# A change to a kernel

A Trainium2 kernel in raw Bass. Each change is traced through the code before it is run; then its result is given, and at the end why.

## The inputs

From the reference program:

~~~python
D_MODEL = 1024
BATCH = 1
SEQ = 256
DEPTH = 1
POOL_WIDTH = D_MODEL // 2
POOL_WINDOWS = (2, 4, 8, 16)
POOL_GROUPS = len(POOL_WINDOWS)
POOL_GROUP_DIM = POOL_WIDTH // POOL_GROUPS
HEAD_DIM = 64
ATTN_WIDTH = D_MODEL - POOL_WIDTH
ATTN_HEADS = ATTN_WIDTH // HEAD_DIM
MIX_WIDTH = POOL_WIDTH + ATTN_WIDTH
MOBA_BLOCK = 256
MOBA_TOPK = 3
Q_CHUNK = 128
ROPE_THETA = 10000.0
MEM_LEN = 256
XATTN_HEADS = 4
XATTN_HEAD_DIM = D_MODEL // XATTN_HEADS
D_FF = 2816
CONV_WIDTH = 3
EPS = 1e-6
GRID_W = 64
CTX_LEN = 256
N_HEADS = 6
QK_NOPE_DIM = 128
QK_ROPE_DIM = 64
V_HEAD_DIM = 128
Q_LORA_RANK = 384
KV_LORA_RANK = 256
MLA_WIDTH = N_HEADS * V_HEAD_DIM
FOURIER_GROUPS = 4
FOURIER_GROUP_DIM = 64
FOURIER_WIDTH = FOURIER_GROUPS * FOURIER_GROUP_DIM
MIX_WIDTH_2 = MLA_WIDTH + FOURIER_WIDTH
IN_PROJ_WIDTH = FOURIER_WIDTH + Q_LORA_RANK + KV_LORA_RANK + QK_ROPE_DIM
ROPE_BASE = 10000.0
Q_BLOCK = 128
N_EXPERTS = 32
TOP_K = 4
D_FF_2 = 1024
SWIGLU_LIMIT = 7.0
RMS_EPS = 1e-6
def setup_inputs(seed=0):
    out = dict(first_inputs(seed))
    for name, value in second_inputs(seed + 1).items():
        if name != "x":
            out[name + "_2"] = value
    return out
def setup_inputs(seed=0):
    import zlib
    import numpy as np
    out = dict(_drawn_inputs(seed))
    spreads = {}
    factors = {'q_norm_g': 2.785,
     'norm_xattn_g': 3.32,
     'xq_norm_g': 3.2,
     'conv_b': 4.195,
     'b_mod_2': 2.775,
     'norm_attn_pre_2': 3.139,
     'norm_attn_post_2': 3.244,
     'norm_ffn_post_2': 5.172,
     'norm_q_lat_2': 7.01,
     'norm_kv_lat_2': 5.187,
     'b_router_2': 3.148,
     'b_gate_2': 8.0,
     'b_up_2': 8.0,
     'b_down_2': 8.0}
    for name, (base, spread) in spreads.items():
        noise = np.random.default_rng([zlib.crc32(name.encode()), seed]).standard_normal(out[name].shape)
        drawn = base * np.exp(spread * noise) if base else spread * noise
        out[name] = __import__('jax').numpy.asarray(drawn.astype(out[name].dtype))
    for name, factor in factors.items():
        out[name] = (out[name] * factor).astype(out[name].dtype)
    return out
~~~

## The kernel

This version passes the check below. Parts that the changes do not touch are left out, as marked.

~~~python
import concourse.bass as bass
import numpy as np
from concourse import mybir
from contextlib import ExitStack
D, T, P = 1024, 256, 128
DC = D // P
RING = 12
TILES = 16
HEADS, HEAD = 8, 64
XHEADS, XHEAD = 4, 256
FF = 2816
FF_CHUNKS = FF // P
LHEADS, NOPE, ROPE, VDIM = 6, 128, 64, 128
QLAT, KVLAT, FOUR = 384, 256, 256
EXPERTS, TOPK = 32, 4
# ... lines 16 to 19 left out
EXTRA_MAX = T * TOPK // (SLOTS + 1)
# ... lines 21 to 137 left out
def build_program(nc, input_in, mem_in, ctx_in, front_w, gate_w, up_w, down_w, table_in,
# ... lines 139 to 144 left out
    with stack:
# ... lines 146 to 174 left out
        ones = sb("ones", [P, P])
        extra_e = sb("extra_e", [P, 16], I32)
        n_extra = sb("n_extra", [P, 1], I32)
        top_i = sb("top_i", [P, 2, 8], U32)
# ... lines 179 to 184 left out
        choice = sb("choice", [P, 2, TOPK, EXPERTS])
# ... lines 186 to 197 left out
        mod_n = [BIG[:, i:i + 2, :].rearrange("p a n -> p (a n)") for i in (12, 14, 12)]
        first_up = BIG[:, 14:16, :]
        QL = M[:, 0:3, :]
        KVL = M[:, 3:7, :].rearrange("p (c t) n -> p c (t n)", c=2)
        UF = KX[:, 0:2, :]
        KR = KX[:, 2:4, :].rearrange("p t n -> p (t n)")
        QR = KX[:, 4:7, :]
        QN = CT[:, 0:6, :]
        KN = BIG[:, 0:12, :].rearrange("p (h t) n -> p h (t n)", h=LHEADS)
        V2 = BIG[:, 12:24, :].rearrange("p (t a) n -> p t (a n)", t=4)
        DFT = VX[:, :, :]
        cosN = [DFT[:, t, :] for t in range(2)]
        sinN = [DFT[:, 2 + t, :] for t in range(2)]
        cos_sin_c = DFT[:, 4, :]
        four_w = DFT[:, 5, :].rearrange("p (c d) -> p c d", c=2)
        cos2, sin2 = DFT[:, 6, :], DFT[:, 7, :]
        MIX2 = PR[:, :, :].rearrange("p a (b n) -> p (a b) n", n=T)
        RTOK = CT[:, :, :].rearrange("p (t a) n -> p t (a n)", t=2)
        XTOK = X[:, :, :].rearrange("p (t a) n -> p t (a n)", t=2)
        UTOK = H[:, :, :].rearrange("p (t a) n -> p t (a n)", t=2)
        flat = lambda s, i, n=2: s[:, i:i + n, :].rearrange("p a n -> p (a n)")
        mix_gain, out_gain = flat(MIX2, 4, 4), flat(HOLD, 0, 4)
        junk = [flat(MIX2, 0), flat(MIX2, 2)]
        YT = [flat(SQ, 0, 4), flat(SQ, 4, 4)]
        XS = MIX2[:, 0:4, :].rearrange("p a (b s) -> p (a b) s", s=2 * SLOTS)
        expert_act = [flat(MIX2, 4), flat(MIX2, 6)]
        gate_n, up_n = flat(SQ, 0), flat(SQ, 2)
        gate_f, up_f = gate_n, up_n
        down_n = flat(SQ, 4)
        b_down = par[:, PARAM_N - T:PARAM_N]
        table_e = flat(MIX2, 6).rearrange("p (i e) -> p i e", i=16)
        GT, GT_last = SQ[:, 7, :], CT[:, 0, :]
        gates_t = choice[:, :, :, :].rearrange("p t k e -> p (t k e)")
        logits_e = SQ[:, 0, :]
        PICKG = SQ[:, 6, :].rearrange("p (t s) -> p t s", t=2)
        spent = iter(range(SPENT_N))
        def reused(n):
            at = next(spent)
            for _ in range(n - 1):
                next(spent)
            return tab[:, at:at + n]
        router_w_at, router_g_at = reused(T), reused(T)
        router_w = router_w_at.rearrange("p (c e) -> p c e", c=DC)
        router_g = router_g_at.rearrange("p (c e) -> p c e", c=DC)
        b_gate = router_w_at.rearrange("p (e c) -> p e c", c=DC)
        b_up = router_g_at.rearrange("p (e c) -> p e c", c=DC)
        logits = reused(64).rearrange("p (t e) -> p t e", t=2)
        router_b = reused(32)
        spare = router_b
        ff_second_read = tab[:, 2 * T + 96:2 * T + 96 + 512]
        PICK = reused(T).rearrange("p (t s) -> p t s", t=2)
        picked = reused(64).rearrange("p (t e) -> p t e", t=2)
        rank = reused(64).rearrange("p (t e) -> p t e", t=2)
        counts, blocks_e, blocks_sum = reused(32), reused(32), reused(32)
        extra_f, extra_base = reused(16), reused(16)
        top_v = reused(16).rearrange("p (t k) -> p t k", t=2)
        top_f = reused(16).rearrange("p (t k) -> p t k", t=2)
        gates = ctx_rstd[:, 164:228].rearrange("p (t e) -> p t e", t=2)
        top_x = ctx_rstd[:, 228:244].rearrange("p (t k) -> p t k", t=2)
        extra_rank = ctx_rstd[:, 244:246]
        shift_e, shift_wide, shift_row = ctx_rstd[:, 160:161], ctx_rstd[:, 0:128], ctx_rstd[:, 128:160]
        stash = [flat(s, i, DC) for s, i in ((HOLD, 0), (M, 0), (VX, 0), (KX, 0), (BIG, 0), (PT, 0),
                                             (BIG, DC), (BIG, 2 * DC))]
        late_slab = stash[3:7]
        single_slab = [flat(H, 0, DC), flat(MIX, 0, DC), flat(CT, 0, DC)]
        mod_w = [flat(s, 0, DC) for s in (M, KX, PT)]
        first_mod_w = [flat(s, 0, DC) for s in (VX, KX, VX, KX, VX, H)] + [flat(BIG, DC, DC), flat(H, 0, DC)]
        def mod_home(n):
            if n < DC:
                return first_mod_w[n], 1 - n % 2, n // 2 + 1
            i = (n - DC) % 3
            return mod_w[i], i, (n - DC) // 3 + 1 + (DC // 2 if i < 2 else 0)
        mod_sum = [[flat(HOLD, 0, DC), flat(CT, 0, DC)], [flat(MIX2, 0, DC)], [flat(BIG, 2 * DC, DC)]]
        wide_gate_n, wide_gate_f = flat(M, 0, 4), flat(M, 4, 4)
        wide_up_n, wide_up_f = flat(VX, 0, 4), flat(VX, 4, 4)
        wide_sig, wide_act = wide_gate_n, wide_gate_f
        wide_down_n = wide_up_n
        bank = [stack.enter_context(nc.psum_tensor(f"bank{i}", [P, 512], F32)) for i in range(8)]
        total = bank[0:4]
        bank_gate, bank_up, bank_down, bank_turn = bank[4:8]
# ... lines 278 to 285 stand in the diff
        cross_bank = bank[4:8]
        chunk_here = [sem(f"chunk_here{i}") for i in range(RING)]
        expert_here = [sem(f"expert_here{i}") for i in range(RING)]
        refill_here = [sem(f"first_refill_here{i}") for i in range(2)]
        product_done = sem("product_done")
        evacuated = [sem(f"evacuated{i}") for i in range(4)]
        stash_here = [sem(f"stash_here{i}") for i in range(STASH)]
        single_here = [sem(f"single_here{i}") for i in range(len(SINGLES))]
        late_here = [sem(f"late_here{i}") for i in range(len(LATE))]
        s_in = {n: sem(f"loaded_{n}") for n in
                ("x0", "x1", "par", "mem", "ctx", "tab", "pool", "dft", "moe_tables", "moe_bias", "wr",
                 "mix_gain", "out_gain")}
        s_sq = sem("squares_ready")
        s_wide_sq = sem("wide_squares_ready")
        s_sum = sem("squares_added")
        s_add = sem("squares_step")
        s_mod = sem("modulation_step")
        mod_here = [sem(f"modulation_here{i}") for i in range(3)]
        s_quarter = sem("quarter_sums_ready")
        s_merge = sem("quarters_merged")
        s_row_of = sem("condition_rows_ready")
        s_q_root = sem("cross_query_roots")
        s_ff_gained = sem("first_up_input_ready")
        s_x_gained = sem("first_input_ready")
        first_here = [sem(f"first_quarter_chunk_here{i}") for i in range(2)]
        s_f_sum = sem("ff_input_summed")
        s_f_root = sem("ff_input_root")
        s_ff_first = sem("first_up_scaled")
        s_h = sem("normed_ready")
        s_wide_h = sem("wide_normed_ready")
        s_rs = sem("times_rstd_ready")
        s_mod_h = sem("modulated_ready")
        s_res = sem("residual_ready")
        s_act = sem("act_step")
        s_dve = sem("dve_step")
        s_root = sem("root_ready")
        s_soft = sem("probs_ready")
        s_exp = sem("exp_ready")
        s_max = sem("scores_ready")
        s_scored = sem("latent_scores_done")
        s_cross_scored = sem("cross_scores_done")
        s_rot = sem("rotated_ready")
        s_pooled = sem("pooled_ready")
        s_halves = sem("halves_exchanged")
        s_silu_c = sem("silu_c_ready")
        s_ff_up = sem("ff_up_done")
        s_ff_base = sem("ff_conv_base")
        s_ff_conv = sem("ff_conv_done")
        s_ff_silu = sem("ff_silu_done")
        s_ff_tap = sem("ff_tap_done")
        s_xrank = sem("extra_rank_ready")
        s_ff_act = sem("ff_act_ready")
        s_ff_down = sem("ff_down_done")
        s_ff_sums = sem("ff_sums_done")
        s_ff_seven = sem("ff_seven_product_done")
        s_ff_read = sem("ff_seven_product_read")
        s_gate_v = sem("top_exp_ready")
        s_router = sem("router_step")
        s_picked = sem("slots_picked")
        s_weighted = sem("slots_weighted")
        s_gath = sem("tokens_gathered")
        s_xs = sem("tokens_ready")
        s_chunk = sem("expert_chunk_done")
        s_gate_n = sem("gate_read")
        s_gate_t = sem("gate_turned")
        s_gate_b = sem("gate_biased")
        s_gate_f = sem("gate_clamped")
        s_up_n = sem("up_read")
        s_up_t = sem("up_turned")
        s_up_b = sem("up_biased")
        s_up_f = sem("up_clamped")
        s_sig = sem("sigmoid_ready")
        s_ug = sem("up_times_gate")
        s_ea = sem("expert_act_ready")
        s_gt = sem("weights_turned")
        s_gtev = sem("weights_turned_ready")
        s_down_n = sem("down_read")
        s_comb = sem("outputs_summed")
        s_half_down = sem("last_down_half_done")
        s_half_n = sem("last_down_half_read")
# ... lines 366 to 385 left out
        s_lt = sem("logits_turned")
# ... lines 387 to 414 left out
        def bcast(ap, n):
            return ap.unsqueeze(2).broadcast_to([ap.shape[0], ap.shape[1], n])
# ... lines 417 to 691 left out
        def _(pe):
# ... lines 693 to 717 left out
            def keep_warm(n, idle=None):
                for _ in range(n):
                    pe.matmul((idle or bank[7])[:, 0:P], ones[:, :], ones[:, :], start=True, stop=True)
            def sum_squares(name, of, ready):
                o = begin(name)
                for k in range(DC):
                    ready(k)
                    mm = pe.matmul(o[:, 0:T], ones[:, :], of[:, k, :], start=(k == 0), stop=(k == DC - 1))
# ... lines 726 to 728 left out
            def sum_added(o, of, chunks, stage):
                summed(pe, stage)
                for k in range(chunks):
                    mm = pe.matmul(o[:, 0:T], ones[:, :], of[:, k, :], start=(k == 0), stop=(k == chunks - 1))
# ... lines 733 to 810 left out
            def head_sums(name, j, stage):
                o = begin(name)
                summed(pe, stage)
                end(pe.matmul(o[:, :], ones[:, :], SQ[:, 4 * j:4 * j + 4:2, :], start=True, stop=True))
# ... lines 815 to 877 left out
            def query_sums(j):
                summed(pe, f"xq{j}")
                o = begin(f"xqs{j}")
                for i in range(2):
                    for t in range(2):
                        mm = pe.matmul(o[:, 2 * i + t:2 * i + t + 1], SQ[:, 4 * j + 2 * i, t * P:(t + 1) * P],
                                       ones[:, 0:1], start=True, stop=True)
                end(mm)
            for j in range(4):
                if j:
                    quartered(f"xq{j}")
                else:
# ... lines 890 to 892 left out
                    for t in range(2):
                        for c in range(2):
                            mm = pe.matmul(o[:, t:t + 1], SQ[:, c, t * P:(t + 1) * P], ones[:, 0:1],
# ... lines 896 to 1000 left out
            for half in range(2):
# ... lines 1002 to 1007 left out
                if half == 0:
                    summed(pe, "f")
                    for c in range(2):
                        mm = pe.matmul(bank[4][:, 0:T], ones[:, :], SQ[:, c, :], start=(c == 0), stop=(c == 1))
# ... lines 1012 to 1051 left out
            end(pe.matmul(o[:, :], ones[:, :], SQ[:, 0:2, :], start=True, stop=True))
# ... lines 1053 to 1056 left out
            for c in range(3):
                mm = pe.matmul(o[:, 0:T], ones[:, :], SQ[:, 4 + c, :], start=(c == 0), stop=(c == 2))
# ... lines 1059 to 1157 left out
                if h + 2 < LHEADS:
                    latent_attend(h + 1)
            residual_rows(2)
            residual_rows(3)
            latent_attend(LHEADS - 1)
            read(pe, "fw")
            def mix_product(o, of, w, ks=range(4)):
                for k in ks:
                    mm = pe.matmul(o[:, :], of[:, k, :], w(k), start=(k == 0), stop=(k == 3))
                return mm
            def mix_tile(k_half, half):
                return lambda k: tile((FIRST_CHUNK["w2o"] + 2 * half + k_half) * TILES + 4 * k, 4)
            def mix_sum(w):
                return lambda k: w[:, k * 512:(k + 1) * 512]
            def mix_sums_here(n):
                pe.wait_ge(s_quarter, QUARTER_SUMS["mix_w"] + n)
            def turn_rows(t):
                for half in range(2):
                    pe.wait_ge(s_xnew, 2 * t + half + 1)
                    o = begin(f"yt{2 * t + half}")
                    for c in range(4):
                        at = (4 * half + c) * P
                        mm = pe.transpose(o[:, c * P:(c + 1) * P], XTOK[:, t, at:at + P], ident)
                    end(mm)
            def router_product(t):
                pe.wait_ge(s_rg, 1)
                for c in range(DC):
                    if c % 4 == 0:
                        read(pe, f"yt{2 * t + c // 4}")
                    q = c % 4
                    mm = pe.matmul(logits_of[t][32 * q:32 * (q + 1), :], router_g[:, c, :],
                                   YT[t][:, c * P:(c + 1) * P], start=(c < 4), stop=(c >= 4))
                mm.then_inc(s_lg, 1)
            def turn_logits(t):
                pe.wait_ge(s_lge, t + 1)
                pe.matmul(turned_of[t], logits_e[:, t * P:(t + 1) * P], const("fold"),
                          start=True, stop=True).then_inc(s_lt, 1)
            for k in range(4):
                read(pe, f"ao{k}")
            end(mix_product(begin("w2o0"), mix_of(0, 0), mix_tile(0, 0)))
            pe.wait_ge(s_in["wr"], 32)
            for c in range(DC):
                q = c % 4
                mm = pe.matmul(shift_at[32 * q:32 * (q + 1), :], router_w[:, c, :], mod[:, 3 * DC + c, :],
                               start=(c < 4), stop=(c >= 4))
            mm.then_inc(s_shift, 1)
            for k in range(4, LHEADS):
                read(pe, f"ao{k}")
            end(mix_product(begin("w2o1"), mix_of(1, 0), mix_tile(1, 0)))
            mix_sums_here(1)
            end(mix_product(begin("w2o2"), mix_s[0], mix_sum(mix_t1)))
            mix_sums_here(2)
            end(mix_product(begin("w2o3"), mix_s[1], mix_tile(0, 0)))
            pe.wait_ge(s_shift_w, 1)
            pe.matmul(shift_row_at, shift_wide, const("fold"), start=True, stop=True).then_inc(s_shift, 1)
            end(mix_product(begin("w2o4"), mix_s[3], mix_tile(1, 1)))
            mix_sums_here(3)
            end(mix_product(begin("w2o5"), mix_s[2], mix_tile(0, 1)))
            turn_rows(0)
            mix_sums_here(4)
            o = begin("w2o6")
            last = mix_of(1, 1), mix_sum(mix_t4)
            mix_product(o, *last, range(0, 2))
            router_product(0)
            mix_product(o, *last, range(2, 3))
            turn_logits(0)
            end(mix_product(o, *last, range(3, 4)))
            def gather_half(t, half):
                to = (bank_down, bank_turn)[half]
                for c in range(4):
                    at = (4 * half + c) * P
                    mm = pe.matmul(to[:, c * P:(c + 1) * P], XTOK[:, t, at:at + P], PICK[:, t, :],
                                   start=(t == 0 and c == 0), stop=(t == 1), skip_group_check=True)
                return mm
            keep_warm(8, slot_bank("gt"))
            turn_rows(1)
            pe.wait_ge(s_choice, 1)
            pe.matmul(rank_of_half[0], const("before"), picked[:, 0, :], start=True,
                      stop=True).then_inc(s_rk, 1)
            keep_warm(2, slot_bank("gt"))
# ... lines 1238 to 1248 stand in the diff
            pe.matmul(counts_at, ones[:, :], picked[:, 1, :], start=False, stop=True).then_inc(s_rk, 1)
            def turn_gates():
                pe.wait_ge(s_router, 2)
                o = begin("gt")
                for t in range(2):
                    for q in range(4):
                        mm = pe.matmul(o[32 * q:32 * (q + 1), t * P:(t + 1) * P], gates[:, t, :], ident,
                                       start=True, stop=True)
                end(mm)
            def sum_base():
                for name in ("w2o6", "yt2", "yt3", "gt"):
                    read(pe, name)
                pe.wait_ge(s_in["moe_tables"], 16)
                for part in range(2):
                    if part:
                        pe.wait_ge(s_base, 4)
                    for t in range(2):
                        for half in range(2):
                            q = 2 * half + part
                            of = slice(32 * q, 32 * (q + 1))
                            mm = pe.matmul(total[2 * t + half][:, part * T:(part + 1) * T],
                                           gates_t[of, t * P:(t + 1) * P], b_down[of, :],
                                           start=(part == 0), stop=True, skip_group_check=True)
                            if part == 0:
                                mm.then_inc(s_base, 1)
            def gather(g, bank_read):
                pe.wait_ge(s_picked, g + 1)
                for half, to in enumerate((bank_down, bank_gate)):
                    if half == 1:
                        bank_read()
                    for c in range(4):
                        for t in range(2):
                            at = (4 * half + c) * P
                            mm = pe.matmul(to[:, c * P:(c + 1) * P], XTOK[:, t, at:at + P],
                                           PICK[:, t, :], start=(t == 0), stop=(t == 1))
                    mm.then_inc(s_gath, 1)
            def in_ring(r, moved=None):
                slot = (r + FIRST_SLOT) % RING
                here = 16 * (r // RING + 1)
                if moved is None and r in (RING, RING + 2):
                    pe.wait_ge(refill_here[(r - RING) // 2], 16)
                elif moved is None and r in SINGLY:
                    pe.wait_ge(expert_here[slot + 1], 16)
                else:
                    pe.wait_ge(expert_here[slot - slot % 2], here if moved is None else moved + here)
                return ring[:, slot, :]
            def expert_product(to, tokens, chunks, first, turns):
                for c in chunks:
                    at = first + c
                    if turns is None and at in SINGLES:
                        pe.wait_ge(single_here[SINGLES.index(at)], 16)
                        weights = single_slab[SINGLES.index(at)]
                    elif turns is None and at in STASHED:
                        pe.wait_ge(stash_here[at - STASHED.start], 16)
                        weights = stash[at - STASHED.start]
                    elif turns is None and at in LATE:
                        pe.wait_ge(late_here[at - LATE.start], 16)
                        weights = late_slab[at - LATE.start]
                    elif turns is None:
                        weights = in_ring(ring_turn(at))
                    else:
                        weights = in_ring(at, turns * 16)
                    for i in range(2):
                        k = 2 * c + i
                        for half in range(2):
                            mm = pe.matmul(to[half * SLOTS:(half + 1) * SLOTS, :], tokens(k),
                                           weights[:, half * D + i * HALF:half * D + (i + 1) * HALF],
                                           start=(k == 0), stop=(k == DC - 1))
                    mm.then_inc(s_chunk, 1)
            def member(m):
                return lambda k: XS[:, k, m * SLOTS:(m + 1) * SLOTS]
            def activated(b):
                def operand(k):
                    at = (2 * (k % 4) + k // 4) * SLOTS
                    return expert_act[b][:, at:at + SLOTS]
                return operand
            def turn_blocks(of, done):
                for j in range(4):
                    mm = pe.transpose(bank_turn[:, j * P:(j + 1) * P], of[:, j * P:(j + 1) * P], ident)
                mm.then_inc(done, 1)
            def turn_weights():
                for t in range(2):
                    mm = pe.transpose(bank_gate[:, t * P:(t + 1) * P], PICKG[:, t, :], ident)
# ... lines 1332 to 1343 left out
            def last_down(half, chunks):
                to = (bank_up, bank_down)[half]
# ... lines 1346 to 1367 left out
            def expert(e, m, turns, first, next_pair, here=None, combined=None, later=False, base=False, final=False):
                if m == 0:
                    pe.wait_ge(s_xs, here * 2)
                expert_product(bank_gate, member(m), range(4), first, turns)
# ... lines 1372 to 1376 left out
                expert_product(bank_up, member(m), range(2), first + PART, turns)
# ... lines 1378 to 1382 left out
                expert_product(bank_up, member(m), range(2, 4), first + PART, turns)
# ... lines 1384 to 1408 left out
            for c in range(PART):
                pe.wait_ge(s_xs, c + 1)
                expert_product(bank_gate, member(0), range(c, c + 1), 0, None)
            expert_product(bank_up, member(0), range(2), PART, None)
            pe.wait_ge(s_gate_n, 1)
            turn_blocks(gate_n, s_gate_t)
            expert_product(bank_up, member(0), range(2, 4), PART, None)
# ... lines 1416 to 1438 left out
            def double_expert(e):
# ... lines 1440 to 1442 left out
                wide_product((bank_gate, bank_up), wide_tokens, first, None)
# ... lines 1444 to 1446 left out
                turn_wide(wide_gate_n, (bank_gate, bank_up), s_gate_t)
# ... lines 1448 to 1453 left out
                turn_wide(wide_up_n, (bank_turn, bank_up), s_up_t)
                combine(e)
                gather(pair_at + 1, lambda: pe.wait_ge(s_up_b, e + 1))
            def expert_after_double(e):
                first, pair_at = chunk_of(e), (e + 1) // 2
                pe.wait_ge(s_xs, 4 * pair_at + 4)
                expert_product(bank_gate, member(0), range(4), first, None)
                expert_product(bank_up, member(0), range(2), first + PART, None)
                pe.wait_ge(s_gate_n, e + 1)
                turn_blocks(gate_n, s_gate_t)
                expert_product(bank_up, member(0), range(2, 4), first + PART, None)
# ... lines 1465 to 1520 left out
            with pe.If(n > 0):
                with pe.Fori(0, n) as i:
# ... lines 1523 to 1527 left out
                    expert_product(bank_gate, member(0), range(4), EXPERT_CHUNKS - BESIDE, i)
                    expert_product(bank_up, member(0), range(2), EXPERT_CHUNKS - BESIDE + PART, i)
# ... lines 1530 to 1533 left out
                    expert_product(bank_up, member(0), range(2, 4), EXPERT_CHUNKS - BESIDE + PART, i)
# ... lines 1535 to 1537 left out
                    keep_warm(11, bank_up)
                    pe.wait_ge(s_ea, item + 1)
                    expert_product(bank_down, activated(0), range(4), EXPERT_CHUNKS - BESIDE + 2 * PART, i)
                    keep_warm(3, bank_up)
# ... lines 1542 to 1544 left out
        def _(act):
            n_act, n_sq = [0], [0]
            def step(ins):
                ins.then_inc(s_act, 1)
                n_act[0] += 1
                act.wait_ge(s_act, n_act[0])
# ... lines 1551 to 1857 left out
            def tokens(g, second=bank_gate):
# ... lines 1859 to 1872 left out
            def gate_and_up(item, gate_done, up_done, b, first=False):
# ... lines 1874 to 1876 left out
                act.activation(gate_n, bank_gate[:, :], ACT.Copy).then_inc(s_gate_n, 1)
# ... lines 1878 to 1882 left out
                act.activation(up_n, bank_up[:, :], ACT.Copy).then_inc(s_up_n, 1)
# ... lines 1884 to 1891 left out
            def double_expert(e):
                act.wait_ge(s_chunk, e * ITEM_CHUNKS)
                act.activation(wide_gate_n[:, 0:HALF], bank_gate[:, :], ACT.Copy)
                act.activation(wide_gate_n[:, HALF:D], bank_up[:, :], ACT.Copy).then_inc(s_gate_n, 1)
# ... lines 1896 to 1918 left out
            act.activation(down_n, bank_up[:, :], ACT.Copy).then_inc(s_down_n, 1)
# ... lines 1920 to 1944 left out
        def _(dve):
            n_dve, n_h, n_soft, n_rot = [0], [0], [0], [0]
            def step(ins, to=s_dve, n=n_dve):
                ins.then_inc(to, 1)
                n[0] += 1
                dve.wait_ge(to, n[0])
# ... lines 1951 to 1980 left out
            def taken(r, of):
                n = MOD_N // P
                return dve.tensor_tensor(mod[:, r * n:(r + 1) * n, :],
                                         of[:, :].rearrange("p (m v) -> p m v", v=32)[:, :, 0:2],
                                         bcast(param("b_mod", r * n, n), 2), ADD)
# ... lines 1986 to 2010 left out
            step(dve.memset(ones[:, :], 1.0))
# ... lines 2012 to 2412 left out
                    normalise(((0, 2 * T),), HEADS + XHEADS + unit, 2 * t + i)
            for h in range(0, LHEADS, 2):
                for t in range(2):
                    latent_max(h, t)
                    latent_normalise(h, t)
            for j in range(4):
                t, half = divmod(j, 2)
                full(dve, f"xt{j}")
                evac(dve, dve.tensor_copy(RTOK[:, t, half * HALF:(half + 1) * HALF],
                                          slot_bank(f"xt{j}")[:, :]), f"xt{j}")
            dve.wait_ge(s_in["wr"], 32)
            dve.tensor_tensor(router_g, router_w, bcast(gains[:, 3, :], EXPERTS), MUL).then_inc(s_rg, 1)
            E = EXPERTS
            iota = const("iota")
            n_router = [0]
            def mix_input_sums():
                at = QUARTER_SUMS["mix_in"]
                s1, s2, s3, s4 = mix_s
                for h in range(LHEADS):
                    read(dve, f"ao{h}")
                read(dve, "fw")
                dve.tensor_tensor(s1, mix_of(0, 1), mix_of(1, 1), ADD).then_inc(s_quarter, 1)
                dve.tensor_tensor(s3, mix_of(0, 0), mix_of(0, 1), SUB).then_inc(s_quarter, 1)
                dve.wait_ge(s_quarter, at + 1)
                dve.tensor_tensor(s2, s1, mix_of(0, 0), SUB).then_inc(s_quarter, 1)
                dve.wait_ge(s_quarter, at + 3)
                dve.tensor_tensor(s4, mix_of(1, 0), s2, SUB).then_inc(s_quarter, 1)
            mix_w = {}
            for k_half in range(2):
                for half in range(2):
                    mix_w[k_half, half] = mix_ring(k_half, half)
            def mix_here(k_half, half):
                _, slot, here = mix_w[k_half, half]
                dve.wait_ge(chunk_here[slot], here)
            def mix_weight_sum(n):
                at = QUARTER_SUMS["mix_w"]
                b00, b10, b01, b11 = [mix_w[k_half, half][0] for half in range(2) for k_half in range(2)]
                if n == 1:
                    mix_here(0, 0)
                    mix_here(0, 1)
                    dve.tensor_tensor(mix_t1, b01, b00, SUB).then_inc(s_quarter, 1)
                elif n == 2:
                    mix_here(1, 1)
                    full(dve, "w2o0")
                    dve.wait_ge(s_quarter, at + 1)
                    dve.tensor_tensor(b00, b11, mix_t1, SUB).then_inc(s_quarter, 1)
                elif n == 3:
                    dve.tensor_tensor(b01, b11, b01, SUB).then_inc(s_quarter, 1)
                else:
                    mix_here(1, 0)
                    full(dve, "w2o2")
                    dve.wait_ge(s_quarter, at + 2)
                    dve.tensor_tensor(mix_t4, b10, b00, SUB).then_inc(s_quarter, 1)
            def mix_gained(t, half, of):
                at = slice(half * HALF, (half + 1) * HALF)
                step(dve.tensor_tensor(XTOK[:, t, at], of, mix_gain[:, at], MUL))
            def rstd(at, root_done, t):
                dve.wait_ge(root_done, t + 1)
                return dve.reciprocal(stats[:, at:at + 1], stats[:, at:at + 1])
            def new_rows(t):
                step(rstd(74 + t, s_mix_root, t))
                for half in range(2):
                    at = slice(half * HALF, (half + 1) * HALF)
                    dve.scalar_tensor_tensor(out=XTOK[:, t, at], in0=XTOK[:, t, at],
                                             scalar=stats[:, 74 + t:75 + t], in1=RTOK[:, t, at],
                                             op0=MUL, op1=ADD).then_inc(s_xnew, 1)
            def rows_turned(t):
                for half in range(2):
                    name = f"yt{2 * t + half}"
                    full(dve, name)
                    evac(dve, dve.tensor_copy(YT[t][:, half * HALF:(half + 1) * HALF],
                                              slot_bank(name)[:, :]), name)
            def copy_logits(t):
                dve.wait_ge(s_lg, t + 1)
                dve.tensor_copy(logits_e[:, t * P:(t + 1) * P], logits_of[t]).then_inc(s_lge, 1)
            def top_logits(t):
                dve.wait_ge(s_lt, t + 1)
                step(dve.scalar_tensor_tensor(out=logits[:, t, :], in0=turned_of[t],
                                              scalar=stats[:, 82 + t:83 + t], in1=shift_row,
                                              op0=MUL, op1=ADD))
# ... lines 2493 to 2501 stand in the diff
                step(dve.tensor_scalar(rank[:, t, :], picked[:, t, :], -UNPICKED, UNPICKED, MUL, ADD))
            def place_choice(t):
                dve.wait_ge(s_rk, t + 1)
                step(dve.tensor_tensor(rank[:, t, :], rank_of_half[t], rank[:, t, :], ADD))
            n_choice = [0]
            def pick_half(t, ranks):
                for m, rank_of in enumerate(ranks):
                    ins = dve.tensor_scalar(PICK[:, t, m * SLOTS:(m + 1) * SLOTS], iota[:, 0:SLOTS],
                                            rank_of(t), stats[:, 82 + t:83 + t], ALU.is_equal, MUL)
                return ins
            def pick(ranks):
                pick_half(0, ranks)
                pick_half(1, ranks).then_inc(s_picked, 1)
            def ranks_of(e):
                return lambda t: rank[:, t, bass.ds(e, 1)]
            opening_pair = [ranks_of(expert_at(0)), ranks_of(expert_at(1))]
            low, high = slice(0, HALF), slice(HALF, D)
            mixed = lambda n: slot_bank(f"w2o{n}")[:, :]
            mix_input_sums()
            mix_weight_sum(1)
            mix_weight_sum(2)
            dve.wait_ge(s_shift, 1)
            step(dve.tensor_copy(shift_e, shift_at[:, 0:1]))
            dve.tensor_scalar(shift_wide, ones[:, :], shift_e, None, MUL).then_inc(s_shift_w, 1)
            read(dve, "w2o0")
            full(dve, "w2o1")
            evac(dve, dve.tensor_tensor(XTOK[:, 0, low], mixed(1), mix_one, ADD), "w2o1")
            mix_weight_sum(3)
            mix_weight_sum(4)
            dve.wait_ge(s_in["mix_gain"], 16)
            dve.wait_ge(s_mix_sq, 1)
            mix_gained(0, 0, XTOK[:, 0, low])
            full(dve, "w2o3")
            evac(dve, dve.tensor_tensor(mix_u2, mixed(3), mix_one, ADD), "w2o3")
            evac(dve, dve.tensor_tensor(mix_u4, mixed(2), mix_u2, ADD), "w2o2")
            full(dve, "w2o4")
            evac(dve, dve.tensor_tensor(mix_o01, mixed(4), mix_u4, ADD), "w2o4")
            mix_gained(0, 1, mix_o01)
            new_rows(0)
            dve.wait_ge(s_shift, 2)
            step(dve.tensor_tensor(shift_row, shift_row_at, router_b, ADD))
            rows_turned(0)
            rstd(82, s_row_root, 0).then_inc(s_row_rstd, 1)
            full(dve, "w2o5")
            dve.tensor_tensor(XTOK[:, 1, high], mixed(5), mix_u4, ADD).then_inc(s_mix_high, 1)
            evac(dve, dve.tensor_tensor(XTOK[:, 1, low], mixed(5), mix_u2, ADD), "w2o5")
            copy_logits(0)
            dve.wait_ge(s_mix_high, 1)
            dve.wait_ge(s_mix_sq, 3)
            mix_gained(1, 1, XTOK[:, 1, high])
            top_logits(0)
            full(dve, "w2o6")
            evac(dve, dve.tensor_tensor(mix_o10, mixed(6), XTOK[:, 1, low], ADD), "w2o6")
            mix_gained(1, 0, mix_o10)
            mark_choice(0)
            new_rows(1)
            sum_choice(0)
            rows_turned(1)
            place_choice(0)
            pick_half(0, opening_pair).then_inc(s_pick0, 1)
            copy_logits(1)
            rstd(83, s_row_root, 1).then_inc(s_row_rstd, 1)
            dve.wait_ge(s_row_rstd, 2)
            top_logits(1)
            mark_choice(1)
            sum_choice(1)
            place_choice(1)
            pick_half(1, opening_pair).then_inc(s_picked, 1)
            for t in range(2):
                ins = dve.tensor_scalar(stats[:, 64 + t:65 + t], top_v[:, t, 0:1], -1.0, None, MUL)
            step(ins, s_router, n_router)
            dve.wait_ge(s_rk, 3)
            dve.tensor_copy(counts, counts_at).then_inc(s_counts, 1)
            dve.wait_ge(s_counts, 1)
            def weigh(e, rank_of):
                for t in range(2):
                    ins = dve.tensor_scalar(PICKG[:, t, :], iota, rank_of(t),
                                            gates[:, t, bass.ds(e, 1)], ALU.is_equal, MUL)
                ins.then_inc(s_weighted, 1)
            as3 = lambda ap: ap.rearrange("p (c s) -> p c s", c=DC)
            bias = lambda b, e: bcast(b[:, bass.ds(e, 1), :].rearrange("p o c -> p (o c)"), SLOTS)
# ... lines 2583 to 2601 left out
            def weights_turned(item, GT=GT):
                dve.wait_ge(s_gt, item + 1)
                dve.tensor_copy(GT, bank_gate[:, 0:T]).then_inc(s_gtev, 1)
# ... lines 2605 to 2611 left out
            def pick_wide(e):
                for t in range(2):
                    ins = dve.tensor_scalar(PICK[:, t, :], const("slots"), rank[:, t, bass.ds(e, 1)],
                                            stats[:, 82 + t:83 + t], ALU.is_equal, MUL)
                ins.then_inc(s_picked, 1)
            def add_bias(to, banks, b, e, done):
                for half in range(2):
                    wide_bias = b[:, bass.ds(e, 1), half:DC:2].rearrange("p o c -> p (o c)")
                    ins = dve.tensor_tensor(
                        to[:, half * HALF:(half + 1) * HALF].rearrange("p (c s) -> p c s", c=4),
                        banks[half][:, :].rearrange("p (c s) -> p c s", c=4), bcast(wide_bias, P), ADD)
                ins.then_inc(done, 1)
            def double_expert(item, e):
                dve.wait_ge(s_gate_t, item + 1)
                add_bias(wide_gate_f, (bank_gate, bank_up), b_gate, e, s_gate_b)
# ... lines 2627 to 2629 left out
                for t in range(2):
                    ins = dve.tensor_scalar(PICKG[:, t, :], const("slots"), rank[:, t, bass.ds(e, 1)],
                                            gates[:, t, bass.ds(e, 1)], ALU.is_equal, MUL)
                ins.then_inc(s_weighted, 1)
                dve.wait_ge(s_up_t, item + 1)
                add_bias(wide_up_f, (bank_turn, bank_up), b_up, e, s_up_b)
# ... lines 2636 to 2644 left out
            for t in range(2):
                dve.wait_ge(s_gate_v, t + 1)
                step(dve.reciprocal(stats[:, 68 + t:69 + t], stats[:, 66 + t:67 + t]))
                step(dve.tensor_tensor(choice[:, t, :, :], choice[:, t, :, :],
                                       bcast(top_x[:, t, 0:TOPK], E), MUL))
# ... lines 2650 to 2660 left out
            step(dve.scalar_tensor_tensor(out=order_f[:, :], in0=const("natural"), scalar=big_f[:, 0:1],
                                          in1=const("swap"), op0=ALU.is_equal, op1=MUL))
# ... lines 2663 to 2670 left out
            step(dve.tensor_scalar(hot[:, :], iota[:, 0:E], big_f[:, 0:1], None, ALU.is_equal))
# ... lines 2672 to 2679 left out
            step(dve.tensor_copy(n_extra[:, :], blocks_sum[:, E - 1:E]))
            step(dve.tensor_tensor(table_e, over(blocks_sum, 16), bcast(iota[:, 0:16], E), ALU.is_le))
# ... lines 2682 to 2687 left out
            step(dve.tensor_scalar(extra_f, extra_f, big_f[:, 0:1], None, ALU.is_equal))
# ... lines 2689 to 2816 left out
    both = lambda n: up[:, n].reshape(-1, P, P)
# ... lines 2818 to 2893 left out
~~~

## The check

Each version is built for the chip and then run in the instruction-level simulator with its race detector on. The run must end, and the outputs must be finite and agree with the reference within bounds. A version can fail by a data race, a semaphore race, a deadlock, NaN or inf, wrong values, a read of memory that it has not written, or a refusal by the build. The simulator fills memory that was never written with NaN and refuses most reads of bytes that still belong to an earlier tile. The race detector takes semaphore waits and drains, with what follows from them, as order. Queue order serves between TensorE's matmuls and transposes, except in the row-tile case below; on another engine it does not order a compute instruction's write after an earlier compute instruction's read, whatever the distance. It also counts as data races, when nothing orders them, two engines on one PSUM bank and 32-partition quadrant, reads included; two matmuls from different row tiles of one tiling mode into one bank and quadrant; and two Pool instructions in which different Q7 cores both read or both write the same 16 partitions, the cores being counted from each operand's start partition. A wait on an engine's compute instruction covers its earlier compute instructions. Most reads of SBUF or PSUM bytes last written under another tensor's name are refused, padding included.

## Change 1, to the kernel above

~~~diff
--- before.py
+++ after.py
@@ -278,8 +278,8 @@
         logits_of = [bank_gate[:, t * P:(t + 1) * P] for t in range(2)]
         shift_at = bank_gate[:, 2 * P:2 * P + 2]
         turned_of = [bank_up[:, t * EXPERTS:(t + 1) * EXPERTS] for t in range(2)]
-        rank_of_half = [bank_up[:, (2 + t) * EXPERTS:(3 + t) * EXPERTS] for t in range(2)]
-        counts_at = bank_gate[:, 288:288 + EXPERTS]
+        rank_of_half = [bank_up[:, 2 * EXPERTS:3 * EXPERTS], bank_gate[:, 288:288 + EXPERTS]]
+        counts_at = bank_up[:, 3 * EXPERTS:4 * EXPERTS]
         shift_row_at = bank_up[:, 5 * EXPERTS:6 * EXPERTS]
         ff_total = bank[4:8]
         score_bank = [bank[4:6], bank[6:8]]
@@ -1238,11 +1238,11 @@
             router_product(1)
             keep_warm(1, slot_bank("gt"))
             turn_logits(1)
+            pe.matmul(rank_of_half[1], ones[:, :], picked[:, 0, :], start=True, stop=False)
             pe.wait_ge(s_pick0, 1)
             gather_half(0, 0)
             gather_half(0, 1)
             pe.wait_ge(s_choice, 2)
-            pe.matmul(rank_of_half[1], ones[:, :], picked[:, 0, :], start=True, stop=False)
             pe.matmul(rank_of_half[1], const("before"), picked[:, 1, :], start=False,
                       stop=True).then_inc(s_rk, 1)
             pe.matmul(counts_at, ones[:, :], picked[:, 0, :], start=True, stop=False)
@@ -2493,9 +2493,8 @@
                 step(dve.max(top_v[:, t, :], logits[:, t, :]))
                 step(dve.max_index(top_i[:, t, :], top_v[:, t, :], logits[:, t, :]))
             def mark_choice(t):
-                step(dve.tensor_copy(top_f[:, t, :], top_i[:, t, :]))
                 step(dve.tensor_tensor(choice[:, t, :, :], over(iota[:, 0:E], TOPK),
-                                       bcast(top_f[:, t, 0:TOPK], E), ALU.is_equal))
+                                       bcast(top_i[:, t, 0:TOPK], E), ALU.is_equal))
             def sum_choice(t):
                 step(dve.tensor_reduce(picked[:, t, :], choice[:, t, :, :].rearrange("p k e -> p e k"),
                                        AX.X, ADD), s_choice, n_choice)
~~~

### Trace

1. Hunks in order.
   - Views: `rank_of_half[1]` moves from `bank_up` columns 96:128 to `bank_gate` columns 288:320, and `counts_at` moves the opposite way. `rank_of_half[0]` stays at `bank_up` 64:96.
   - PE: the opening matmul of `rank_of_half[1]` (ones × `picked[:, 0, :]`) moves ahead of the waits on `s_pick0` and `s_choice` 2.
   - DVE: `mark_choice` drops the copy into `top_f`, with its `s_dve` step, and compares fp32 `iota` directly with U32 `top_i`.

2. Columns. `bank_gate` holds logits at 0:128 and 128:256, shift at 256:258, and now rank at 288:320. `bank_up` holds turned logits at 0:64, rank 0 at 64:96, counts at 96:128 and the shift row at 160:192. Nothing overlaps, and fp32 column 319 is below 512.

3. Is `picked[:, 0, :]` ready for the hoisted matmul? `sum_choice(0)` writes it and increments `s_choice` to 1. PE ran `pe.wait_ge(s_choice, 1)` before the `rank_of_half[0]` matmul, ahead in its queue. The operand is ready, and `sum_choice(1)` writes the other slice.

4. Can the hoisted write meet a read of `bank_gate`? The preceding `turn_logits(1)` contains `pe.wait_ge(s_lge, 2)`, which `copy_logits(1)` increments after reading `logits_of[1]`. That wait covers the earlier DVE reads: `logits_of[0]` and `shift_at`. DVE then runs `rstd`, `top_logits(1)` (a `bank_up` read), `mark_choice(1)` and `sum_choice(1)`. Its next `bank_gate` read is `place_choice(1)`, behind `s_rk` 2. No printed ACT line reads this bank here. The window is clear of PE against DVE.

5. Does the accumulation survive the gap? The Trainium skill's PSUM page says `first_mm` clears written bits across the whole bank in the quadrants written. The hoisted `start=True` clears the logits' bits, but both logits groups are closed and copied. Between it and `start=False`, PE issues only `gather_half(0, 0)` and `gather_half(0, 1)`, into `bank_down` and `bank_turn`. Bits at 288:320 remain set, so `before × picked[1]` adds onto `ones × picked[0]`. `turn_logits(1)` and the warmers precede the opener. The rank value is unchanged.

6. Counts now open with `start=True` in `bank_up`. Which readers remain? `s_choice` 2 follows `top_logits(1)` and, earlier in DVE order, `place_choice(0)`, so the reads of `turned_of[1]`, rank 0 and the shift row are covered. `rank_of_half[0]` was consumed, so clearing its bits costs nothing. While DVE reads rank 1 in `bank_gate` after `s_rk` 2, PE writes counts in `bank_up`: different banks, the mirror of the former split. Leaving both in one bank would have collided; the swap avoids that.

7. Semaphore `s_rk`: rank 0 gives 1, rank 1's closing matmul gives 2, and the closing counts matmul gives 3. The hoisted matmul has no increment. `place_choice(0)`, `place_choice(1)` and `dve.wait_ge(s_rk, 3)` retain their meanings. `s_pick0` depends on `s_rk` 1 only, so no cycle arises.

8. Later overwrites. Expert 0 writes `bank_gate` through `expert_product(bank_gate, member(0), ...)`, then `bank_up`. The guard that protected the old counts read from the first of these is not printed, but a guard before the `bank_gate` write also precedes the later `bank_up` write in PE order. The rank 1 read finishes before `s_picked`, earlier than the counts copy. An unseen warmer on `bank_up` between them cannot be checked.

9. `mark_choice` operands: `bcast(top_i[:, t, 0:TOPK], E)` has shape [128, 4, 32], as with `top_f`. VectorE computes in fp32 and converts integer operands, exactly below 2^24; indices are 0 to 31. `is_equal` is not a raw-bit operation, so 5 equals 5.0. Both inputs are SBUF tensors spanning all partitions, hence the same start quadrant. The Trainium skill does not say that two tensor inputs must share a dtype.

10. Is `top_i` complete before the compare? `step(dve.max_index(top_i...))` increments and waits on `s_dve`, so the read follows the write. The removed `step` also removes its count, and the local `n_dve` stays consistent. No printed engine other than DVE waits on `s_dve`. `top_f` keeps its `reused(16)` allocation, so later views do not shift. No other printed line reads `top_f`; left-out lines cannot be checked.

11. Weighing. No printed line gives a failure. The riskiest new access is the early write into `bank_gate`, closed by `pe.wait_ge(s_lge, t + 1)` inside `turn_logits(1)`. Residual doubt lies with mixed-dtype acceptance, unseen users of `top_f`, and unseen PE writes to `bank_up` before the counts copy. The forecast is a pass.

Verdict before the run: it passes the check (chance of passing: 86 in 100).

### Result

The version passed the check. It also gave the right result on a Trainium2 chip.

## Why change 1 passed

A near version failed with a data race:

~~~text
PsumBankConflict: PSUM bank conflict (core 0): DVE READ(bank5) and the earlier PE WRITE(bank5) both use PSUM bank 5, partitions 0-31, and nothing orders them: the earlier instruction is PE instruction #1851 and engine DVE is only synchronized with PE instructions through #1850.
Prior Instruction I-3533 :  PE Matmult out=[dt.float32@bank5_set+96:[[512, 128], [1, 32]]] in=[dt.float32@tab_set+864:[[1828, 128], [1, 32]], dt.float32@ones_set:[[128, 128], [1, 128]]] start_tensor_calc=True stop_tensor_calc=False tile_size=(128, 128) tile_position=(0, 0) 
[cut]
~~~

From that version to this one:

~~~diff
--- before.py
+++ after.py
@@ -279,6 +279,6 @@
         shift_at = bank_gate[:, 2 * P:2 * P + 2]
         turned_of = [bank_up[:, t * EXPERTS:(t + 1) * EXPERTS] for t in range(2)]
-        rank_of_half = [bank_up[:, (2 + t) * EXPERTS:(3 + t) * EXPERTS] for t in range(2)]
-        counts_at = bank_gate[:, 288:288 + EXPERTS]
+        rank_of_half = [bank_up[:, 2 * EXPERTS:3 * EXPERTS], bank_gate[:, 288:288 + EXPERTS]]
+        counts_at = bank_up[:, 3 * EXPERTS:4 * EXPERTS]
         shift_row_at = bank_up[:, 5 * EXPERTS:6 * EXPERTS]
         ff_total = bank[4:8]
@@ -1240,5 +1240,4 @@
             turn_logits(1)
             pe.matmul(rank_of_half[1], ones[:, :], picked[:, 0, :], start=True, stop=False)
-            pe.matmul(counts_at, ones[:, :], picked[:, 0, :], start=True, stop=False)
             pe.wait_ge(s_pick0, 1)
             gather_half(0, 0)
@@ -1247,4 +1246,5 @@
             pe.matmul(rank_of_half[1], const("before"), picked[:, 1, :], start=False,
                       stop=True).then_inc(s_rk, 1)
+            pe.matmul(counts_at, ones[:, :], picked[:, 0, :], start=True, stop=False)
             pe.matmul(counts_at, ones[:, :], picked[:, 1, :], start=False, stop=True).then_inc(s_rk, 1)
             def turn_gates():
~~~

The delicate place is the hoisted opener `pe.matmul(rank_of_half[1], ones[:, :], picked[:, 0, :], start=True, stop=False)`, directly after `turn_logits(1)`. Once `s_lt` reaches 2, DVE's `top_logits(1)` reads `turned_of[1]` in `bank_up`, while PE can already run the opener.

In the near version `rank_of_half[1]` was `bank_up` columns 96:128. The message names a PE write at `bank5_set+96`, instruction #1851, with DVE synchronized only through #1850. The read is likely the one in `top_logits(1)`.

Here `rank_of_half = [bank_up[:, 2 * EXPERTS:3 * EXPERTS], bank_gate[:, 288:288 + EXPERTS]]` puts the opener in the other bank. Its last earlier DVE read is `copy_logits(1)`, covered by `pe.wait_ge(s_lge, t + 1)` in `turn_logits(1)`. `counts_at` takes the `bank_up` place, and its opener stays after `pe.wait_ge(s_choice, 2)`, which follows `top_logits(1)` on DVE. While DVE reads rank 1 in `bank_gate`, PE writes counts in `bank_up`.

The deciding rule, from the PSUM skill page and the message, is that two engines on one bank and quadrant need an order, whatever the columns. In the kernel before the change, the rank opener itself stood after `pe.wait_ge(s_choice, 2)`.

The trace in hindsight. The forecast was right. Steps 4 and 6 decided it: the `s_lge` wait clears `bank_gate`, and `s_choice` 2 clears `bank_up` for the counts.

One side remark in step 7 is false: "`s_pick0` depends on `s_rk` 1 only". On the DVE queue `pick_half(0, opening_pair)` also follows `new_rows(1)` and `rows_turned(1)`, which waits for the transposes that `turn_rows(1)` issues. PE issues those before its wait on `s_pick0`, so there is still no cycle.

Step 8 inferred an unprinted guard; step 10 left unseen `top_f` users open. The result settles both for this build, along with the fp32 and U32 compare.

To carry over. When an accumulation opener is hoisted above a semaphore wait, list every read by another engine in its whole PSUM bank that the dropped wait used to cover, and check that a remaining wait covers each one or that the opener now targets a bank free of such reads.
